# A change to a kernel

A Trainium2 kernel in Tile. Each change is traced through the code before it is run; then its result is given, and at the end why.

## The inputs

From the reference program:

~~~python
D_MODEL = 1024
BATCH = 1
SEQ = 1024
DEPTH = 1
HEAD_DIM = 64
N_HEADS_A = 8
N_HEADS_B = 8
N_HEADS = N_HEADS_A + N_HEADS_B
D_A = N_HEADS_A * HEAD_DIM
D_B = N_HEADS_B * HEAD_DIM
D_MIX = D_A + D_B
N_IDX_HEADS = 4
IDX_DIM = 64
TOPK_MAX = 256
DIL_PATTERNS = ((128, 1), (512, 4), (2048, 16))
BLOCK = 128
N_BUCKETS = 32
MAX_DISTANCE = 128
EPS = 1e-6
SPLITS = (D_A, D_A, D_A, D_A, N_IDX_HEADS * IDX_DIM, IDX_DIM, N_IDX_HEADS, D_B, D_B, D_B, D_B)
D_IN = sum(SPLITS)
kernel_name = "hybrid_dsa_dilated_parallel_heads"
_drawn_inputs = setup_inputs
def setup_inputs(seed: int = 0) -> dict:
    key = jax.random.key(seed)
    ks = jax.random.split(key, 9)
    x = jax.random.normal(ks[0], (BATCH, SEQ, D_MODEL), jnp.float32)
    norm_gain = 1.0 + 0.02 * jax.random.normal(ks[1], (DEPTH, D_MODEL), jnp.float32)
    w_in = jax.random.normal(ks[2], (DEPTH, D_MODEL, D_IN), jnp.float32) * D_MODEL ** -0.5
    w_out = jax.random.normal(ks[3], (DEPTH, D_MIX, D_MODEL), jnp.float32) * D_MIX ** -0.5
    rel_bias = 0.1 * jax.random.normal(ks[4], (N_BUCKETS, N_HEADS), jnp.float32)
    q_norm_a = 1.0 + 0.02 * jax.random.normal(ks[5], (DEPTH, HEAD_DIM), jnp.float32)
    k_norm_a = 1.0 + 0.02 * jax.random.normal(ks[6], (DEPTH, HEAD_DIM), jnp.float32)
    q_norm_b = 1.0 + 0.02 * jax.random.normal(ks[7], (DEPTH, HEAD_DIM), jnp.float32)
    k_norm_b = 1.0 + 0.02 * jax.random.normal(ks[8], (DEPTH, HEAD_DIM), jnp.float32)
    return {"x": x, "norm_gain": norm_gain, "w_in": w_in, "w_out": w_out, "rel_bias": rel_bias,
            "q_norm_a": q_norm_a, "k_norm_a": k_norm_a, "q_norm_b": q_norm_b, "k_norm_b": k_norm_b}
def setup_inputs(seed=0):
    import zlib
    import numpy as np
    out = dict(_drawn_inputs(seed))
    spreads = {}
    factors = {'norm_gain': 8.0,
     'rel_bias': 8.0,
     'q_norm_a': 8.0,
     'k_norm_a': 8.0,
     'q_norm_b': 8.0,
     'k_norm_b': 8.0}
    for name, (base, spread) in spreads.items():
        noise = np.random.default_rng([zlib.crc32(name.encode()), seed]).standard_normal(out[name].shape)
        drawn = base * np.exp(spread * noise) if base else spread * noise
        out[name] = __import__('jax').numpy.asarray(drawn.astype(out[name].dtype))
    for name, factor in factors.items():
        out[name] = (out[name] * factor).astype(out[name].dtype)
    return out
~~~

## The kernel

This version passes the check below.

~~~python
import math
from contextlib import ExitStack
import numpy as np
import concourse.bass as bass
import concourse.tile as tile
from concourse import mybir
from concourse._compat import with_exitstack
F32 = mybir.dt.float32
F32R = mybir.dt.float32r
BF16 = mybir.dt.bfloat16
I16 = mybir.dt.int16
I32 = mybir.dt.int32
U16 = mybir.dt.uint16
AF = mybir.ActivationFunctionType
OP = mybir.AluOpType
AX = mybir.AxisListType
S = 1024
D = 1024
P = 128
NB = S // P
KT = D // P
HD = 64
NPAIR = 8
TOPK = 256
EPS = 1e-6
NEG = -1e30
FILL = -3e38
IDXC = 324
ROWL = 1152
ORDER = [4, 5, 6, 7, 0, 1, 2, 3]
CFG = dict(
    w=9, raw=3, praw=2, kst=3, q=4, v=5, g=5, qT=2, T=2, L=6, pt=2, s=2, proj=2, ptp=2, o=1, tr=1,
    qhl=1, kb=1, f2=3, wpos=0, kdel=(7.5, 13, 16), gw=(7, 8, 7, 8, 8, 8, 9, 9), goff=5, lead=2, late=6,
    outa=3, sq=0.4, qt=0.9, sel=((0, [2, 3], -8, 34), (0, [4, 5, 6], -6, 29), (1, [7], -4, 30)),
    as_=0.5, ab=0.5, at=0.3, gpos=0.7, ahead=1, c0=4, ik=0.3, iq=0.3, is_=0.4,
)
@with_exitstack
def kernel_body(ctx: ExitStack, tc: tile.TileContext, xT, x, w_idx, w_pair, w_out, gain,
                       rel_bias, onehot, lnn, qna, kna, qnb, knb, out):
    nc = tc.nc
    PSUM = bass.MemoryType.PSUM
    cp = ctx.enter_context(tc.tile_pool(name="const", bufs=1))
    sm = ctx.enter_context(tc.tile_pool(name="small", bufs=4))
    xp = ctx.enter_context(tc.tile_pool(name="xT", bufs=1))
    wp = ctx.enter_context(tc.tile_pool(name="w", bufs=1))
    ps = ctx.enter_context(tc.tile_pool(name="ps", bufs=1, space=PSUM))
    dr = ctx.enter_context(tc.tile_pool(name="dr", bufs=1, space=bass.MemoryType.DRAM))
    def f32(ap):
        return ap.bitcast(F32)
    rg = ctx.enter_context(tc.tile_pool(name="rings", bufs=1, side="right"))
    left = ExitStack()
    p1 = left.enter_context(tc.tile_pool(name="p1", bufs=1))
    marks = []
    now = [0.0]
    def mark(ins):
        marks.append((now[0], ins))
    def pace(ins):
        old = [m for m in marks if m[0] <= now[0] - CFG["ahead"]]
        if old:
            tc.add_manual_dep(ins.ins, old[-1][1].ins.name,
                              mybir.DependencyInfo(mybir.DependencyClass.NoSync, mybir.DependencyReason.DATA),
                              reason="pace")
    def load_w_kt(src, eng=None):
        hi = wp.tile([P, 512], F32R, name="wh", tag="wh", bufs=CFG["w"])
        lo = wp.tile([P, 512], F32R, name="wl", tag="wl", bufs=CFG["w"])
        raw = wp.tile([P, 512], F32, name="raw", tag="raw", bufs=CFG["raw"])
        nc.sync.dma_start(raw, src)
        nc.scalar.copy(hi, raw)
        (eng or nc.gpsimd).tensor_tensor(lo, raw, f32(hi), OP.subtract)
        return hi, lo
    turn = [0]
    def stage(shape):
        turn[0] ^= 1
        return wp.tile(shape, F32, name="stage", tag=("wl", "wh")[turn[0]], bufs=CFG["w"])
    def load_wi_kt(src):
        raw = stage([P, IDXC])
        nc.sync.dma_start(raw, src)
        return raw
    def split_wi_kt(kt):
        raw = Wi[kt]
        hi = p1.tile([P, IDXC], F32R, name="wih", tag="wih", bufs=KT)
        lo = p1.tile([P, IDXC], F32R, name="wil", tag="wil", bufs=KT)
        nc.scalar.copy(hi, raw)
        (nc.vector if kt % 2 else nc.gpsimd).tensor_tensor(lo, raw, f32(hi), OP.subtract)
        Wi[kt] = hi, lo
    gt = cp.tile([P, KT], F32, name="gt")
    nc.sync.dma_start(gt, gain)
    Wi = []
    Wi.append(load_wi_kt(w_idx[0]))
    jp = p1.tile([P, P], F32, name="jp", tag="jp", bufs=1)
    nc.gpsimd.iota(jp, pattern=[[1, P]], base=0, channel_multiplier=-1, allow_small_or_imprecise_dtypes=True)
    identr = cp.tile([P, P], F32R, name="identr")
    nc.vector.tensor_scalar(identr, jp, 0.0, None, op0=OP.is_equal)
    identf = f32(identr)
    mhalf = cp.tile([P, 8], F32, name="mhalf")
    nc.vector.memset(mhalf, -0.5)
    rr = cp.tile([P, NB], F32, name="rr")
    sc = {i: cp.tile([P, (i + 1) * P], F32, name=f"sc{i}") for i in range(2, NB)}
    xh, xl, xtok, xraw = {}, {}, {}, {}
    def load_x(tb):
        xraw[tb] = [stage([P, 4, P]) for j in range(2)]
        for j in range(2):
            n = 2 if tb == 0 and j == 0 else 4
            for a in range(0, 4, n):
                nc.sync.dma_start(xraw[tb][j][:, a:a + n, :], xT[tb, :, 4 * j + a:4 * j + a + n, :])
    def load_tok(tb):
        xtok[tb] = [stage([P, 512]) for j in range(2)]
        for j in range(2):
            nc.sync.dma_start(xtok[tb][j], x[tb * P:(tb + 1) * P, 512 * j:512 * j + 512])
    def split_x(tb, j):
        if j == 0:
            xh[tb] = xp.tile([P, KT, P], F32R, name=f"xh{tb}", tag=f"xh{tb}", bufs=1)
            xl[tb] = xp.tile([P, KT, P], F32R, name=f"xl{tb}", tag=f"xl{tb}", bufs=1)
        n = 2 if tb == 0 and j == 0 else 4
        for a in range(0, 4, n):
            js = slice(4 * j + a, 4 * j + a + n)
            h, l, raw = xh[tb][:, js, :], xl[tb][:, js, :], xraw[tb][j][:, a:a + n, :]
            nc.vector.tensor_tensor(raw, raw, gt[:, js].unsqueeze(2).to_broadcast([P, n, P]), OP.mult)
            nc.scalar.copy(h, raw)
            nc.gpsimd.tensor_tensor(l, raw, f32(h), OP.subtract)
    def row_scale(tb):
        m2 = sm.tile([P, 2], F32, name="m2", tag="m2")
        for j, xt in enumerate(xtok[tb]):
            nc.scalar.activation(xt, xt, AF.Square, accum_out=m2[:, j:j + 1])
        ms = sm.tile([P, 1], F32, name="ms", tag="ms")
        nc.vector.tensor_tensor(ms, m2[:, 0:1], m2[:, 1:2], OP.add)
        nc.vector.tensor_scalar(ms, ms, 1.0 / D, EPS, OP.mult, OP.add)
        nc.gpsimd.tensor_tensor(rr[:, tb:tb + 1], ms, mhalf[:, 0:1], OP.pow)
    def dup_hi(t, h):
        return t.rearrange("p h (a d) -> p h a d", d=HD)[:, :h, 0:3:2, :]
    kist = p1.tile([P, S], F32R, name="kist", tag="kist", bufs=1)
    ihl = {}
    def indexer_proj(tb, W):
        st = {}
        def group(kt):
            if kt == 0:
                st["pp"] = ps.tile([P, 512], F32, name="pi", tag="ptp", bufs=CFG["ptp"])
            pp = st["pp"][:, :IDXC]
            hi, lo = W[kt]
            nc.tensor.matmul(pp, xh[tb][:, kt, :], hi, start=(kt == 0), stop=False)
            nc.tensor.matmul(pp, xh[tb][:, kt, :], lo, start=False, stop=False)
            nc.tensor.matmul(pp, xl[tb][:, kt, :], hi, start=False, stop=(kt == KT - 1))
        def finish():
            pp = st["pp"]
            r = rr[:, tb:tb + 1]
            hl = p1.tile([P, 5, 192], F32R, name="ihl", tag="ihl", bufs=2)
            src = pp[:, :320].rearrange("p (h d) -> p h d", d=64)
            nc.scalar.activation(dup_hi(hl, 5), src.unsqueeze(2).to_broadcast([P, 5, 2, HD]), AF.Copy, scale=r)
            nc.vector.scalar_tensor_tensor(hl[:, :, 64:128], src, r, f32(hl[:, :, 0:64]), OP.mult, OP.subtract)
            wv = sm.tile([P, 4], F32, name="wv", tag="wv")
            nc.vector.tensor_scalar(wv, pp[:, 320:324], r, 1.0 / 16.0, OP.mult, OP.mult)
            ihl[tb] = hl, wv
        return [((j + 0.5) / KT, lambda j=j: group(j)) for j in range(KT)] + [(1.0, finish)]
    def indexer_score(tb):
        hl, wv = ihl[tb]
        qs = {}
        def kpart():
            pk = ps.tile([P, 512], F32R, name="pk", tag="o", bufs=CFG["o"])
            nc.tensor.transpose(pk[:, 0:P], hl[:, 4, 0:P], identr)
            nc.scalar.copy(kist[:, tb * P:(tb + 1) * P], f32(pk[:, 0:P]))
        def qpart(g):
            pq = ps.tile([P, 512], F32R, name="pq", tag="o", bufs=CFG["o"])
            for j in range(2):
                t = hl[:, 2 * g + j, :]
                nc.tensor.transpose(pq[:, (2 * j) * P:(2 * j + 1) * P], t[:, 0:128], identr)
                nc.tensor.transpose(pq[:, (2 * j + 1) * P:(2 * j + 2) * P], t[:, 64:192], identr)
            qt = p1.tile([P, 2, 2, P], F32R, name="qit", tag="qit", bufs=2)
            nc.scalar.copy(qt.rearrange("p a b c -> p (a b c)"), f32(pq))
            qs[g] = qt
        def part(c0, h):
            w = min(512, (tb + 1) * P - c0)
            acc = sc[tb][:, c0:c0 + w]
            qt = qs[h // 2]
            sp = ps.tile([P, 512], F32, name="sp", tag="s", bufs=CFG["s"])
            nc.tensor.matmul(sp[:, :w], qt[:, h % 2, 0, :], kist[:, c0:c0 + w], start=True, stop=False)
            nc.tensor.matmul(sp[:, :w], qt[:, h % 2, 1, :], kist[:, c0:c0 + w], start=False, stop=True)
            if h == 0:
                nc.vector.tensor_scalar(acc, sp[:, :w], 0.0, wv[:, 0:1], OP.max, OP.mult)
            else:
                rl = wp.tile([P, 512], F32, name="rl", tag="raw", bufs=CFG["raw"])
                nc.scalar.activation(rl[:, :w], sp[:, :w], AF.Relu)
                nc.vector.scalar_tensor_tensor(acc, rl[:, :w], wv[:, h:h + 1], acc, OP.mult, OP.add)
        def mask():
            dg = sc[tb][:, tb * P:(tb + 1) * P]
            nc.gpsimd.affine_select(dg, dg, pattern=[[-1, P]], compare_op=OP.is_ge, fill=FILL, base=0, channel_multiplier=1)
        ev = [(CFG["ik"], kpart)]
        if tb >= 2:
            ev += [(CFG["iq"], lambda: qpart(0)), (CFG["iq"] + 0.1, lambda: qpart(1))]
            parts = [(c0, h) for h in range(4) for c0 in range(0, (tb + 1) * P, 512)]
            a = CFG["is_"]
            ev += [(a + (0.98 - a) * (j + 0.3) / len(parts), lambda c0=c0, h=h: part(c0, h)) for j, (c0, h) in enumerate(parts)]
            ev.append((0.99, mask))
        return ev
    def select_mask(i, t, need):
        w = (i + 1) * P
        s = sc[i]
        e, c = scratch(BF16), scratch(I16)
        nc.vector.tensor_scalar(e[:, :w], s, t, None, OP.is_equal)
        nc.vector.tensor_tensor_scan(c[:, :w], e[:, :w], e[:, :w], 0.0, OP.add, OP.add)
        nc.vector.scalar_tensor_tensor(e[:, :w], c[:, :w], need, e[:, :w], OP.is_gt, OP.mult)
        nc.vector.scalar_tensor_tensor(s, s, t, e[:, :w], OP.is_lt, OP.max)
        nc.vector.tensor_scalar(s, s, NEG, None, OP.mult)
    def selector(blocks):
        n = len(blocks)
        thr = cp.tile([P, n], I32, name=f"thr{blocks[0]}")
        cnt = cp.tile([P, n], F32, name=f"cnt{blocks[0]}")
        rej = cp.tile([P, n], I32, name=f"rej{blocks[0]}")
        need = cp.tile([P, n], F32, name=f"need{blocks[0]}")
        def count(j, op, scalar):
            w = (blocks[j] + 1) * P
            nc.vector.tensor_scalar(junk(w), sc[blocks[j]], scalar, None, op, OP.add, accum_out=cnt[:, j:j + 1])
        def update(b):
            if b == 31:
                nc.vector.tensor_scalar(rej, cnt, float(TOPK), -1.0, OP.is_lt, OP.mult)
                nc.vector.tensor_scalar(thr, rej, 1 << 30, None, OP.bitwise_xor)
                return
            nc.vector.tensor_scalar(rej, cnt, float(TOPK), float(1 << b), OP.is_lt, OP.mult)
            if b > 0:
                nc.vector.scalar_tensor_tensor(thr, rej, 1 << (b - 1), thr, OP.bitwise_xor, OP.bitwise_xor)
            else:
                nc.vector.tensor_tensor(thr, rej, thr, OP.bitwise_xor)
        steps = []
        for b in range(31, -1, -1):
            for j in range(n):
                steps.append(lambda j=j, b=b: count(j, OP.is_ge, 0.0 if b == 31 else f32(thr[:, j:j + 1])))
            steps.append(lambda b=b: update(b))
        for j in range(n):
            steps.append(lambda j=j: count(j, OP.is_gt, f32(thr[:, j:j + 1])))
        steps.append(lambda: nc.vector.tensor_scalar(need, cnt, -2.0, 2.0 * TOPK, OP.mult, OP.add))
        for j in range(n):
            steps.append(lambda j=j: select_mask(blocks[j], f32(thr[:, j:j + 1]), need[:, j:j + 1]))
        return steps
    def act_selector(i):
        w = (i + 1) * P
        key = sc[i].bitcast(I32)
        hi = sc[i].bitcast(I16).rearrange("p (n t) -> p n t", t=2)[:, :, 1]
        lo = sc[i].bitcast(U16).rearrange("p (n t) -> p n t", t=2)[:, :, 0]
        bias = cp.tile([P, 1], F32, name=f"abias{i}")
        sgn = cp.tile([P, 1], F32, name=f"asgn{i}")
        rej = cp.tile([P, 1], F32, name=f"arej{i}")
        thr = cp.tile([P, 1], F32, name=f"athr{i}")
        need = cp.tile([P, 1], F32, name=f"aneed{i}")
        def order(c0):
            c1 = min(c0 + 512, w)
            nc.vector.tensor_scalar(sc[i][:, c0:c1], sc[i][:, c0:c1], 0.0, None, OP.add)
            m = scratch(I32)[:, :c1 - c0]
            nc.vector.tensor_scalar(m, key[:, c0:c1], 31, 0x7FFFFFFF, OP.arith_shift_right, OP.bitwise_and)
            nc.vector.tensor_tensor(key[:, c0:c1], key[:, c0:c1], m, OP.bitwise_xor)
        def start(first):
            nc.vector.memset(bias, first)
        def count(src):
            jk = scratch(BF16)
            nc.scalar.activation(jk[:, :w], src, AF.Sign, bias=bias, accum_out=sgn)
        def update(b):
            nc.vector.tensor_scalar(rej, sgn, float(2 * TOPK - w), float(1 << b), OP.is_lt, OP.mult)
            if b:
                nc.vector.scalar_tensor_tensor(bias, bias, -float(1 << (b - 1)), rej, OP.add, OP.add)
            else:
                nc.vector.scalar_tensor_tensor(thr, bias, -0.5, rej, OP.add, OP.add)
        def join(c0):
            c1 = min(c0 + 512, w)
            m = scratch(F32)[:, :c1 - c0]
            nc.vector.tensor_scalar(m, hi[:, c0:c1], thr, 65536.0, OP.add, OP.mult)
            nc.vector.tensor_tensor(sc[i][:, c0:c1], m, lo[:, c0:c1], OP.add)
        def over():
            nc.vector.tensor_scalar(thr, thr, -1.0, None, OP.mult)
            nc.vector.tensor_scalar(junk(w), sc[i], thr, None, OP.is_gt, OP.add, accum_out=sgn)
            nc.vector.tensor_scalar(need, sgn, -2.0, 2.0 * TOPK, OP.mult, OP.add)
        steps = [lambda c0=c0: order(c0) for c0 in range(0, w, 512)]
        for half in range(2):
            steps.append(lambda half=half: start(-32767.5 if half else 0.5))
            for b in range(15, -1, -1):
                steps.append(lambda half=half: count(sc[i] if half else hi))
                steps.append(lambda b=b: update(b))
            if half == 0:
                steps += [lambda c0=c0: join(c0) for c0 in range(0, w, 512)]
        steps += [over, lambda: select_mask(i, thr, need)]
        return steps
    rowd = dr.tile([16, ROWL], F32, name="rowd")
    rowt = {}
    def load_rows():
        rowt["rb"] = cp.tile([32, 16], F32, name="rb")
        nc.sync.dma_start(rowt["rb"], rel_bias)
        negr = p1.tile([16, P], F32, name="negr", tag="jp", bufs=1)
        nc.vector.memset(negr, NEG)
        nc.sync.dma_start(rowd[:, S:S + P], negr)
        for c in range(2):
            oh = rg.tile([32, 512], F32, name="oh", tag="praw", bufs=CFG["praw"])
            nc.sync.dma_start(oh, onehot[:, 512 * c:512 * c + 512])
            ln = stage([16, 512])
            nc.sync.dma_start(ln, lnn[:, 512 * c:512 * c + 512])
            rowt[c] = oh, ln
    def build_rows(c):
        oh, ln = rowt[c]
        pb = ps.tile([P, 512], F32, name="pb", tag="proj", bufs=CFG["proj"])
        nc.tensor.matmul(pb[:16, :], rowt["rb"], oh, start=True, stop=True)
        nc.vector.tensor_tensor(ln, ln, pb[:16, :], OP.add)
        nc.sync.dma_start(rowd[:, 512 * c:512 * c + 512], ln)
    def load_T(head):
        t = sb.tile([P, S], F32, name="T", tag="T", bufs=CFG["T"])
        sk = dr.tile([P, ROWL + 1], F32, name=f"skew{head}")
        row = rowd[head:head + 1, :]
        nc.sync.dma_start(sk[:, :ROWL], bass.AP(tensor=row.tensor, offset=row.offset, ap=[[0, P], [1, ROWL]]))
        base = sk[0:1, 127:128]
        nc.sync.dma_start(t, bass.AP(tensor=base.tensor, offset=base.offset, ap=[[ROWL, P], [1, S]]))
        return t
    gk = {}
    def head_gains():
        for nm, a, b in (("a", qna, kna), ("b", qnb, knb)):
            ga = p1.tile([P, HD], F32, name=f"gq{nm}", tag="gq", bufs=1)
            gb = cp.tile([P, HD], F32, name=f"gk{nm}")
            nc.sync.dma_start(ga, bass.AP(tensor=a.tensor, offset=a.offset, ap=[[0, P], [1, HD]]))
            nc.sync.dma_start(gb, bass.AP(tensor=b.tensor, offset=b.offset, ap=[[0, P], [1, HD]]))
            nc.vector.scalar_tensor_tensor(gb, gb, HD ** -0.5, ga, OP.mult, OP.mult)
            gk[nm] = gb
    class Pair:
        pass
    def make_pair(i):
        p = Pair()
        p.i, p.n = i, ORDER[i]
        p.is_a = p.n < 4
        p.eng = nc.vector if i >= CFG["late"] else nc.gpsimd
        p.q, p.v, p.g, p.k, p.W, p.T, p.hl = {}, {}, {}, {}, {}, {}, {}
        p.duo = [{} for _ in range(NB // 2)]
        return p
    class Item:
        pass
    def proj_item(p, tb):
        it = Item()
        st = {}
        duo, j = p.duo[tb // 2], tb % 2
        def group(kt):
            if kt == 0:
                st["pp"] = ps.tile([P, 512], F32, name="pp", tag="proj", bufs=CFG["proj"])
            pp = st["pp"]
            hi, lo = p.W[kt]
            pace(nc.tensor.matmul(pp, xh[tb][:, kt, :], hi, start=(kt == 0), stop=False))
            nc.tensor.matmul(pp, xh[tb][:, kt, :], lo, start=False, stop=False)
            nc.tensor.matmul(pp, xl[tb][:, kt, :], hi, start=False, stop=(kt == KT - 1))
        def finish():
            if j == 1:
                duo["raw"] = rg.tile([P, 2, 8, HD], F32, name="praw", tag="praw", bufs=CFG["praw"])
            raw = duo["raw"]
            nc.scalar.activation(raw[:, j].rearrange("p h d -> p (h d)"), st["pp"], AF.Copy, scale=rr[:, tb:tb + 1])
            if j == 1:
                return
            sq = rg.tile([P, 2, 4, HD], F32, name="sq", tag="sq", bufs=1)
            nc.scalar.activation(sq, raw[:, :, :4, :], AF.Square)
            ss = sm.tile([P, 8], F32, name="ss", tag="ss")
            nc.vector.tensor_reduce(ss, sq.rearrange("p b h d -> p (b h) d"), AX.X, OP.add)
            nc.vector.tensor_scalar(ss, ss, 1.0 / HD, EPS, OP.mult, OP.add)
            mu = sm.tile([P, 2, 4], F32, name="mu", tag="mu")
            nc.gpsimd.tensor_tensor(mu.rearrange("p b h -> p (b h)"), ss, mhalf, OP.pow)
            v = rg.tile([P, 2, 4, HD], F32R, name="v", tag="v", bufs=CFG["v"])
            nc.scalar.copy(v[:, :, 0:4:3, :], raw[:, :, 4:6, :])
            p.eng.tensor_tensor(v[:, :, 1:3, :], raw[:, :, 4:6, :], f32(v[:, :, 0:4:3, :]), OP.subtract)
            p.v[tb // 2] = v
            th = rg.tile([P, 2, 2, HD], F32, name="th", tag="sq", bufs=1)
            nc.scalar.activation(th, raw[:, :, 6:8, :], AF.Tanh, scale=0.5)
            g = rg.tile([P, 2, 2, HD], F32, name="g", tag="g", bufs=CFG["g"])
            nc.vector.scalar_tensor_tensor(g.rearrange("p b h d -> p b (h d)"), th.rearrange("p b h d -> p b (h d)"), 1.0,
                                           raw[:, :, 6:8, :].rearrange("p b h d -> p b (h d)"), OP.add, OP.mult)
            p.g[tb // 2] = g
            kk = raw[:, :, 2:4, :]
            gb = gk["a" if p.is_a else "b"]
            p.eng.tensor_tensor(kk, kk, gb.unsqueeze(1).unsqueeze(1).to_broadcast([P, 2, 2, HD]), OP.mult)
            duo["mu"] = mu
        def finish2():
            if j == 1:
                return
            raw, mu = duo["raw"], duo["mu"]
            kk = raw[:, :, 2:4, :]
            p.eng.tensor_tensor(kk, kk, mu[:, :, 2:4].unsqueeze(3).to_broadcast([P, 2, 2, HD]), OP.mult)
            k = rg.tile([P, 2, 2, P], F32R, name="k", tag="ktok", bufs=CFG["kb"])
            nc.scalar.copy(k[:, :, :, 0:64], kk)
            p.eng.tensor_tensor(k[:, :, :, 64:128], kk, f32(k[:, :, :, 0:64]), OP.subtract)
            duo["k"] = k
            q = rg.tile([P, 2, 2, HD], F32, name="q", tag="q", bufs=CFG["q"])
            p.eng.tensor_tensor(q, raw[:, :, 0:2, :], mu[:, :, 0:2].unsqueeze(3).to_broadcast([P, 2, 2, HD]), OP.mult)
            p.q[tb // 2] = q
        def later():
            if j == 1:
                return
            pk = ps.tile([P, 2, 2, P], F32R, name="pk", tag="tr", bufs=CFG["tr"])
            for b in range(2):
                for h in range(2):
                    nc.tensor.transpose(pk[:, h, b, :], duo["k"][:, b, h, :], identr)
            s, o = tb // 4, (tb % 4) * P
            if s not in p.k:
                p.k[s] = rg.tile([P, 2, 512], F32R, name="kst", tag="kst", bufs=CFG["kst"])
            nc.scalar.copy(p.k[s][:, :, o:o + 2 * P], f32(pk.rearrange("p h b t -> p h (b t)")))
        it.groups = [lambda kt=kt: group(kt) for kt in range(KT)]
        def weight(kt):
            if kt not in p.W:
                p.W[kt] = load_w_kt(w_pair[p.n, kt], nc.vector if p.i >= CFG["late"] and kt % 2 else None)
        it.finish, it.finish2, it.later = finish, finish2, later
        it.tb = tb
        it.pre = lambda: None
        it.weights = [lambda kt=kt: weight(kt) for kt in range(KT)] if tb == NB - 1 else []
        return it
    mixh_d = dr.tile([NB, P, NPAIR, P], F32, name="mixh_d")
    mixl_d = dr.tile([NB, P, NPAIR, P], F32, name="mixl_d")
    class Unit:
        pass
    def chunks_of(qb):
        return list(range(0, (qb + 1) * P, 512))
    def split_q(p, s):
        q = p.q[s].rearrange("p b h d -> p (b h) d")
        hl = sb.tile([P, 4, 192], F32R, name="qhl", tag="qhl", bufs=CFG["qhl"])
        nc.scalar.copy(dup_hi(hl, 4), q.unsqueeze(2).to_broadcast([P, 4, 2, HD]))
        p.eng.tensor_tensor(hl[:, :, 64:128], q, f32(hl[:, :, 0:64]), OP.subtract)
        p.hl[2 * s] = p.hl[2 * s + 1] = hl
    def transpose_q(p, s):
        hl = p.hl[2 * s]
        for qb in (2 * s + 1, 2 * s):
            pq = ps.tile([P, 512], F32R, name="pq", tag="tr", bufs=CFG["tr"])
            for h in range(2):
                t = hl[:, 2 * (qb % 2) + h, :]
                nc.tensor.transpose(pq[:, (2 * h) * P:(2 * h + 1) * P], t[:, 0:128], identr)
                nc.tensor.transpose(pq[:, (2 * h + 1) * P:(2 * h + 2) * P], t[:, 64:192], identr)
            qt = sb.tile([P, 2, 2, P], F32R, name="qt", tag="qT", bufs=CFG["qT"])
            nc.scalar.copy(qt.rearrange("p a b c -> p (a b c)"), f32(pq))
            p.hl[qb] = qt
    class Block:
        pass
    def make_unit(p, s, h, blk):
        u = Unit()
        u.p, u.s, u.h, u.blk = p, s, h, blk
        L, mns = {}, {}
        def scores(qb, ci, last):
            nk = (qb + 1) * P
            col0 = S - P - P * qb
            c0 = 512 * ci
            w = min(512, nk - c0)
            if qb not in mns:
                mns[qb] = [sm.tile([P, 2], F32, name="mn", tag="mn"), 0]
            mn, done = mns[qb]
            sp = ps.tile([P, 512], F32, name="sp", tag="s", bufs=CFG["s"])
            qt = p.hl[qb]
            kk = p.k[ci][:, h, :w]
            mark(nc.tensor.matmul(sp[:, :w], qt[:, h, 0, :], kk, start=True, stop=False))
            nc.tensor.matmul(sp[:, :w], qt[:, h, 1, :], kk, start=False, stop=True)
            l = sb.tile([P, 512], F32, name="L", tag="L", bufs=CFG["L"])
            bias = p.T[h][:, col0 + c0:col0 + c0 + w]
            if p.is_a and qb >= 2:
                nc.gpsimd.tensor_tensor(l[:, :w], bias, sc[qb][:, c0:c0 + w], OP.add)
                bias = l[:, :w]
            nc.vector.tensor_tensor_reduce(l[:, :w], sp[:, :w], bias, -1.0,
                                           3e38 if done == 0 else mn[:, done - 1:done],
                                           OP.add, OP.min, mn[:, done:done + 1])
            mns[qb][1] = done + 1
            L[qb, ci] = l
            if last:
                j = qb - 2 * s
                for c in range(len(chunks_of(qb))):
                    w = min(512, nk - 512 * c)
                    l = L[qb, c][:, :w]
                    nc.scalar.activation(l, l, AF.Exp, bias=mn[:, done:done + 1], scale=-1.0,
                                         accum_out=blk.den[:, j, h, c:c + 1])
        u.S = []
        for qb in (2 * s + 1, 2 * s):
            cs = list(range(len(chunks_of(qb))))[::-1]
            for c in cs:
                u.S.append(lambda qb=qb, c=c, last=(c == cs[-1]): scores(qb, c, last))
        T = {}
        def pt(kp):
            t = ps.tile([P, 512], F32, name="pt", tag="ptp", bufs=CFG["ptp"])
            slots = [(2 * kp, 2 * s), (2 * kp, 2 * s + 1)]
            slots += [(2 * kp + 1, 2 * s), (2 * kp + 1, 2 * s + 1)] if kp < s else [(2 * kp + 1, 2 * s + 1)]
            for si, (kb, qb) in enumerate(slots):
                o = (kb % 4) * P
                mark(nc.tensor.transpose(t[:, si * P:(si + 1) * P], L[qb, kb // 4][:, o:o + P], identf))
            w = len(slots) * P
            th = sb.tile([P, 512], F32R, name="pth", tag="pth", bufs=CFG["pt"])
            tl = sb.tile([P, 512], F32R, name="ptl", tag="ptl", bufs=CFG["pt"])
            nc.scalar.copy(th[:, :w], t[:, :w])
            nc.vector.tensor_tensor(tl[:, :w], t[:, :w], f32(th[:, :w]), OP.subtract)
            T[kp] = th, tl
        def pv(kp):
            if kp == 0 and h == 0:
                blk.po = ps.tile([P, 2, 256], F32, name="po", tag="o", bufs=CFG["o"])
            po = blk.po
            for j in range(2):
                vv = p.v[kp][:, j, 2 * h:2 * h + 2, :].rearrange("p a b -> p (a b)")
                for n, t in enumerate(T[kp]):
                    if j and kp == s:
                        nc.tensor.matmul(po[:, h, 128:256], vv, t[:, 256:384], start=False, stop=(n == 1))
                    else:
                        nc.tensor.matmul(po[:, h, :], vv, t[:, 256 * j:256 * j + 256],
                                         start=(kp == 0 and j == 0 and n == 0), stop=False)
        u.B = []
        for kp in range(s + 1):
            u.B.append(lambda kp=kp: pt(kp))
            if kp:
                u.B.append(lambda kp=kp: pv(kp - 1))
        u.B.append(lambda: pv(s))
        return u
    def make_gate(p, s, blk):
        if s >= 2:
            nc.vector.tensor_tensor(blk.den[:, :, :, 0], blk.den[:, :, :, 0], blk.den[:, :, :, 1], OP.add)
        rd = sm.tile([P, 2, 2], F32, name="rd", tag="rd")
        nc.vector.reciprocal(rd, blk.den[:, :, :, 0])
        blk.g2 = sb.tile([P, 2, 2, HD], F32, name="g2", tag="g2", bufs=1)
        p.eng.tensor_tensor(blk.g2, p.g[s], rd.unsqueeze(3).to_broadcast([P, 2, 2, HD]), OP.mult)
    def combine(p, s, blk):
        po = blk.po
        pg = ps.tile([P, 512], F32, name="pg", tag="tr", bufs=CFG["tr"])
        for j in range(2):
            nc.tensor.transpose(pg[:, j * P:(j + 1) * P], blk.g2[:, j].rearrange("p h d -> p (h d)"), identf)
        mx = sb.tile([P, 256], F32, name="mx", tag="g2", bufs=1)
        nc.scalar.copy(mx[0:64, :], po[64:128, 0, :])
        nc.scalar.copy(mx[64:128, :], po[0:64, 1, :])
        nc.vector.tensor_tensor(mx[0:64, :], mx[0:64, :], po[0:64, 0, :], OP.add)
        nc.vector.tensor_tensor(mx[64:128, :], mx[64:128, :], po[64:128, 1, :], OP.add)
        nc.vector.scalar_tensor_tensor(mx, mx, 0.5, pg[:, :256], OP.mult, OP.mult)
        mh = sb.tile([P, 256], F32R, name="mh", tag="mh", bufs=1)
        ml = sb.tile([P, 256], F32R, name="ml", tag="ml", bufs=1)
        nc.scalar.copy(mh, mx)
        nc.gpsimd.tensor_tensor(ml, mx, f32(mh), OP.subtract)
        for d, t in ((mixh_d, mh), (mixl_d, ml)):
            nc.sync.dma_start(d[2 * s:2 * s + 2, :, p.n, :].rearrange("b p t -> p b t"),
                              f32(t).rearrange("p (b t) -> p b t", t=P))
    part = dr.tile([S, D], F32, name="part")
    Wo = {}
    def out_item(tb, k0, src, dst):
        it = Item()
        st = {}
        def group(half, j):
            if j == 0 and half == 0:
                st["xr"] = rg.tile([P, 2, 512], F32, name="xr", tag="praw", bufs=CFG["praw"])
                nc.sync.dma_start(st["xr"].rearrange("p a b -> p (a b)"), src[tb * P:(tb + 1) * P, :])
            if j == 0:
                st["pp"] = ps.tile([P, 512], F32, name="pp", tag="proj", bufs=CFG["proj"])
            m, pp = st["m"], st["pp"]
            hi, lo = Wo[half, k0 + j]
            pace(nc.tensor.matmul(pp, m[0][:, j, :], hi, start=(j == 0), stop=False))
            nc.tensor.matmul(pp, m[0][:, j, :], lo, start=False, stop=False)
            nc.tensor.matmul(pp, m[1][:, j, :], hi, start=False, stop=(j == 3))
            if j == 3:
                xr = st["xr"][:, half]
                nc.vector.tensor_tensor(xr, xr, pp, OP.add)
                nc.sync.dma_start(dst[tb * P:(tb + 1) * P, 512 * half:512 * half + 512], xr)
        def pre():
            st["m"] = [xp.tile([P, 4, P], F32R, name="mo", tag=f"{t}{tb}", bufs=1) for t in ("xh", "xl")]
            nc.gpsimd.dma_start(st["m"][0], mixh_d[tb, :, k0:k0 + 4, :])
            nc.gpsimd.dma_start(st["m"][1], mixl_d[tb, :, k0:k0 + 4, :])
        it.pre = pre
        it.groups = [lambda half=half, j=j: group(half, j) for half in range(2) for j in range(4)]
        def weight(half, j):
            Wo[half, k0 + j] = load_w_kt(w_out[half, k0 + j], nc.vector if k0 == 0 and j % 2 else None)
        it.weights = [lambda half=half, j=j: weight(half, j) for half in range(2) for j in range(4)] if tb == NB - 1 else []
        it.finish = it.finish2 = it.later = lambda: None
        it.tb = tb
        return it
    load_x(0)
    for kt in range(1, KT):
        Wi.append(load_wi_kt(w_idx[kt]))
    load_tok(0)
    for tb in range(1, NB):
        load_x(tb)
        load_tok(tb)
    load_rows()
    head_gains()
    for j in range(2):
        split_x(0, j)
        for kt in range(4 * j, 4 * j + 4):
            split_wi_kt(kt)
    pairs = [make_pair(i) for i in range(NPAIR)]
    down = list(range(NB - 1, -1, -1))
    C = []
    for p in pairs:
        C += [proj_item(p, tb) for tb in down]
    C += [out_item(tb, 4, x, part) for tb in down]
    while len(C) < NB * (NPAIR + 1) + CFG["lead"] - 8 + CFG["outa"]:
        C.append(None)
    C += [out_item(tb, 0, part, out) for tb in down]
    units = []
    for p in pairs:
        for s in range(3, -1, -1):
            blk = Block()
            blk.p, blk.s = p, s
            for h in range(2):
                units.append(make_unit(p, s, h, blk))
    def unit(k):
        return units[k] if 0 <= k < len(units) else None
    phase = {}
    waste = cp.tile([P, S], mybir.dt.int8, name="waste")
    def junk(w):
        return waste[:, :w]
    def scratch(dt):
        n = 1024 if dt in (BF16, I16) else 512
        if "sb" in phase:
            return sb.tile([P, n], dt, name="jk", tag="L", bufs=CFG["L"])
        return p1.tile([P, n], dt, name="jk", tag="jk", bufs=1)
    sels = [((act_selector(b[0]) if act else selector(b)), (lo, hi)) for act, b, lo, hi in CFG["sel"]]
    def idx_events(tb):
        ev = []
        for t in (2 * tb + 1, 2 * tb + 2):
            if t < NB:
                p = 0.1 + 0.5 * ((t - 1) % 2)
                ev += [(p, lambda t=t: split_x(t, 0)), (p + 0.25, lambda t=t: split_x(t, 1))]
        for t in (2 * tb, 2 * tb + 1):
            if t < NB:
                ev.append((0.3 + 0.4 * (t % 2), lambda t=t: row_scale(t)))
        if tb < NB:
            ev += indexer_proj(tb, Wi)
        if tb:
            ev += indexer_score(tb - 1)
        if tb in (3, 4):
            ev.append((0.95, lambda: build_rows(tb - 3)))
        return ev
    k0 = -NB - CFG["lead"] - CFG["c0"]
    stream = []
    for n, it in enumerate(C):
        if it is None:
            continue
        t = 8 * n
        stream += [(t + j + 0.5, g) for j, g in enumerate(it.groups)]
        stream += [(t - 8 + j + CFG["wpos"], g) for j, g in enumerate(it.weights)]
        stream += [(t - 4, it.pre), (t + 8, it.finish), (t + 8 + CFG["f2"], it.finish2),
                   (t + 8 + CFG["kdel"][min(it.tb, 2)], it.later)]
    stream.sort(key=lambda e: e[0])
    share = [0]
    for w in CFG["gw"]:
        share.append(share[-1] + w * 64.0 / sum(CFG["gw"]))
    def place(k):
        if 0 <= k <= len(units):
            return 8 * (NB + CFG["lead"]) + CFG["goff"] + 64 * (k // 8) + share[k % 8]
        if k < 0:
            return 8 * (NB + CFG["lead"] + k) + CFG["goff"] * max(0, 1 + k / 4)
        return place(len(units)) + 8 * (k - len(units))
    def run_slot(k):
        ev = []
        if k - k0 <= NB:
            ev += idx_events(k - k0)
        g0, g1 = place(k), place(k + 1)
        while stream and stream[0][0] < g1:
            t, f = stream.pop(0)
            ev.append(((t - g0) / (g1 - g0), f))
        att = []
        u = unit(k - 1)
        if u and u.h == 1:
            att.append(lambda: combine(u.p, u.s, u.blk))
        w = unit(k + 2)
        if w and w.h == 0:
            for h in range(2):
                if h not in w.p.T:
                    ev.append((0.0, lambda h=h: w.p.T.__setitem__(h, load_T(2 * w.p.n + h))))
            ev.append((CFG["sq"], lambda: split_q(w.p, w.s)))
            ev.append((CFG["qt"], lambda: transpose_q(w.p, w.s)))
        a = []
        un = unit(k + 1)
        if un:
            if un.h == 0:
                un.blk.den = sm.tile([P, 2, 2, 2], F32, name="den", tag="den")
            a = list(un.S)
        v = unit(k)
        b = list(v.B) if v else []
        if v and v.h == 1:
            b.insert(int(len(b) * CFG["gpos"]), lambda: make_gate(v.p, v.s, v.blk))
        att += [g for _, g in sorted([((j + CFG["as_"]) / len(a), g) for j, g in enumerate(a)] +
                                     [((j + CFG["ab"]) / len(b), g) for j, g in enumerate(b)], key=lambda t: t[0])]
        ev += [((j + CFG["at"]) / len(att), g) for j, g in enumerate(att)]
        for st, (lo, hi) in sels:
            if lo <= k < hi:
                ss = st[len(st) * (k - lo) // (hi - lo):len(st) * (k + 1 - lo) // (hi - lo)]
                ev += [((j + 0.6) / len(ss), g) for j, g in enumerate(ss)]
        for e in sorted(ev, key=lambda t: t[0]):
            now[0] = k + e[0]
            e[1]()
    k = k0
    while stream or k <= len(units):
        if k == k0 + NB + 1:
            left.close()
            sb = ctx.enter_context(tc.tile_pool(name="sb", bufs=1, reuse_waits="tile"))
            phase["sb"] = sb
        run_slot(k)
        k += 1
def _buckets():
    d = np.arange(S)
    df = np.maximum(d, 1).astype(np.float32)
    large = 16 + (np.log(df / np.float32(16)) / math.log(8.0) * 16).astype(np.int32)
    return np.where(d < 16, d, np.minimum(large, 31))
def _layout(inputs):
    c = np.ascontiguousarray
    x = np.asarray(inputs["x"])[0]
    w_in = np.asarray(inputs["w_in"])[0]
    w_out = np.asarray(inputs["w_out"])[0]
    d = np.arange(S)[::-1]
    bk = _buckets()[d]
    onehot = (np.arange(32)[:, None] == bk[None, :]).astype(np.float32)
    cntn = (d <= 128).astype(int) + ((d % 4 == 0) & (d <= 512)) + (d % 16 == 0)
    row = np.where(cntn > 0, np.log(np.maximum(cntn, 1)), NEG).astype(np.float32)
    lnn = np.zeros((16, S), np.float32)
    lnn[8:] = row
    cols = []
    for n in range(NPAIR):
        if n < 4:
            base = [0, 512, 1024, 1536]
            o = 128 * n
        else:
            base = [2372, 2884, 3396, 3908]
            o = 128 * (n - 4)
        cols.append(np.concatenate([np.arange(b + o, b + o + 128) for b in base]))
    w_pair = np.stack([w_in[:, cc].reshape(KT, P, 512) for cc in cols])
    return {
        "xT": c(x.T.reshape(KT, P, NB, P).transpose(2, 1, 0, 3)),
        "x": c(x),
        "w_idx": c(w_in[:, 2048:2372].reshape(KT, P, IDXC)),
        "w_pair": c(w_pair),
        "w_out": c(w_out.reshape(KT, P, 2, 512).transpose(2, 0, 1, 3)),
        "gain": c(np.asarray(inputs["norm_gain"])[0].reshape(KT, P).T),
        "rel_bias": c(np.asarray(inputs["rel_bias"])),
        "onehot": onehot,
        "lnn": lnn,
        "qna": c(np.asarray(inputs["q_norm_a"])[0]),
        "kna": c(np.asarray(inputs["k_norm_a"])[0]),
        "qnb": c(np.asarray(inputs["q_norm_b"])[0]),
        "knb": c(np.asarray(inputs["k_norm_b"])[0]),
    }
def kernel(**inputs):
    import concourse.bacc as _bacc
    from concourse.bass_utils import run_bass_kernel_spmd as _run
    nc = _bacc.Bacc("TRN2", target_bir_lowering=False, num_devices=1)
    arrays, args = {}, []
    for name, a in _layout(inputs).items():
        arrays[f"in_{name}_dram"] = a
        args.append(nc.dram_tensor(f"in_{name}_dram", a.shape, mybir.dt.from_np(a.dtype), kind="ExternalInput").ap())
    args.append(nc.dram_tensor("out_0_dram", (S, D), F32, kind="ExternalOutput").ap())
    with tile.TileContext(nc, schedule_with_timeline_sim=True) as tc:
        kernel_body(tc, *args)
    r = _run(nc, [arrays], core_ids=[0])
    return np.asarray(r.results[0]["out_0_dram"]).reshape(1, S, D)
~~~

## The check

Each version is built for the chip and then run in the instruction-level simulator with its race detector on. The run must end, and the outputs must be finite and agree with the reference within bounds. A version can fail by a data race, a semaphore race, a deadlock, NaN or inf, wrong values, a read of memory that it has not written, or a refusal by the build. The simulator fills memory that was never written with NaN and refuses most reads of bytes that still belong to an earlier tile. Tile gives a tile its slot at its first write; tiles of one tag take their slots in the order in which the code first writes them, while other ready work may be reordered; a deadlock over slots is found when the kernel is built.

## Change 1, to the kernel above

~~~diff
--- before.py
+++ after.py
@@ -31,7 +31,7 @@
 CFG = dict(
     w=9, raw=3, praw=2, kst=3, q=4, v=5, g=5, qT=2, T=2, L=6, pt=2, s=2, proj=2, ptp=2, o=1, tr=1,
     qhl=1, kb=1, f2=3, wpos=0, kdel=(7.5, 13, 16), gw=(7, 8, 7, 8, 8, 8, 9, 9), goff=5, lead=2, late=6,
-    outa=3, sq=0.4, qt=0.9, sel=((0, [2, 3], -8, 34), (0, [4, 5, 6], -6, 29), (1, [7], -4, 30)),
+    outa=3, sq=0.4, qt=0.9, sel=(([2, 3, 4], (-9, 18, 23, 32)), ([5, 6, 7], (-6, 20, 24, 29))), ask=24,
     as_=0.5, ab=0.5, at=0.3, gpos=0.7, ahead=1, c0=4, ik=0.3, iq=0.3, is_=0.4,
 )
 @with_exitstack
@@ -200,82 +200,105 @@
         nc.vector.scalar_tensor_tensor(e[:, :w], c[:, :w], need, e[:, :w], OP.is_gt, OP.mult)
         nc.vector.scalar_tensor_tensor(s, s, t, e[:, :w], OP.is_lt, OP.max)
         nc.vector.tensor_scalar(s, s, NEG, None, OP.mult)
-    def selector(blocks):
-        n = len(blocks)
-        thr = cp.tile([P, n], I32, name=f"thr{blocks[0]}")
-        cnt = cp.tile([P, n], F32, name=f"cnt{blocks[0]}")
-        rej = cp.tile([P, n], I32, name=f"rej{blocks[0]}")
-        need = cp.tile([P, n], F32, name=f"need{blocks[0]}")
-        def count(j, op, scalar):
-            w = (blocks[j] + 1) * P
-            nc.vector.tensor_scalar(junk(w), sc[blocks[j]], scalar, None, op, OP.add, accum_out=cnt[:, j:j + 1])
-        def update(b):
-            if b == 31:
-                nc.vector.tensor_scalar(rej, cnt, float(TOPK), -1.0, OP.is_lt, OP.mult)
-                nc.vector.tensor_scalar(thr, rej, 1 << 30, None, OP.bitwise_xor)
-                return
-            nc.vector.tensor_scalar(rej, cnt, float(TOPK), float(1 << b), OP.is_lt, OP.mult)
-            if b > 0:
-                nc.vector.scalar_tensor_tensor(thr, rej, 1 << (b - 1), thr, OP.bitwise_xor, OP.bitwise_xor)
-            else:
-                nc.vector.tensor_tensor(thr, rej, thr, OP.bitwise_xor)
+    class Search:
+        pass
+    def search(blocks):
+        g = Search()
+        g.blocks, n = blocks, len(blocks)
+        for nm, dt in (("thr", I32), ("rej", I32), ("top", I32), ("cnt", F32), ("up", F32), ("res", F32), ("need", F32), ("bad", F32)):
+            setattr(g, nm, cp.tile([P, n], dt, name=f"{nm}{blocks[0]}"))
+        g.y8 = cp.tile([P, n, 8], F32, name=f"y8{blocks[0]}")
+        return g
+    def count(g, j, op, scalar, cnt):
+        b = g.blocks[j]
+        nc.vector.tensor_scalar(junk((b + 1) * P), sc[b], scalar, None, op, OP.add, accum_out=cnt[:, j:j + 1])
+    def update(g, b):
+        if b == 31:
+            nc.vector.tensor_scalar(g.rej, g.cnt, float(TOPK), -1.0, OP.is_lt, OP.mult)
+            nc.vector.tensor_scalar(g.thr, g.rej, 1 << 30, None, OP.bitwise_xor)
+            return
+        nc.vector.tensor_scalar(g.rej, g.cnt, float(TOPK), float(1 << b), OP.is_lt, OP.mult)
+        if b > 0:
+            nc.vector.scalar_tensor_tensor(g.thr, g.rej, 1 << (b - 1), g.thr, OP.bitwise_xor, OP.bitwise_xor)
+        else:
+            nc.vector.tensor_tensor(g.thr, g.rej, g.thr, OP.bitwise_xor)
+    def bit_steps(g, bits):
         steps = []
-        for b in range(31, -1, -1):
+        for b in bits:
+            for j in range(len(g.blocks)):
+                steps.append(lambda j=j, b=b: count(g, j, OP.is_ge, 0.0 if b == 31 else f32(g.thr[:, j:j + 1]), g.cnt))
+            steps.append(lambda b=b: update(g, b))
+        return steps
+    def upper_steps(g):
+        return bit_steps(g, range(31, 15, -1))
+    def read_steps(g):
+        n = len(g.blocks)
+        def edge():
+            nc.vector.tensor_scalar(g.top, g.thr, 0x7FFF, None, OP.bitwise_xor)
+        def largest(j, c0):
+            b = g.blocks[j]
+            c1 = min(c0 + 512, (b + 1) * P)
+            y = scratch(F32)[:, :c1 - c0]
+            t = f32(g.top[:, j:j + 1])
+            nc.vector.tensor_scalar(y, sc[b][:, c0:c1], t, FILL, OP.is_gt, OP.mult)
+            nc.vector.tensor_tensor(y, y, sc[b][:, c0:c1], OP.add)
+            nc.vector.max(g.y16[:, j, c0 // 64:c0 // 64 + 8], y)
+        def pick():
+            for j, b in enumerate(g.blocks):
+                if (b + 1) * P > 512:
+                    nc.vector.max(g.y8[:, j, :], g.y16[:, j, :])
+            nc.vector.tensor_scalar(g.up, g.up, -1.0, float(TOPK), OP.mult, OP.add)
+            nc.vector.tensor_scalar(g.up, g.up, 8.0, None, OP.min)
             for j in range(n):
-                steps.append(lambda j=j, b=b: count(j, OP.is_ge, 0.0 if b == 31 else f32(thr[:, j:j + 1])))
-            steps.append(lambda b=b: update(b))
+                nc.vector.scalar_tensor_tensor(g.y8[:, j, :], ranks, g.up[:, j:j + 1], g.y8[:, j, :], OP.is_equal, OP.mult)
+            nc.vector.tensor_reduce(g.res, g.y8, AX.X, OP.add)
+        def proof():
+            nc.vector.tensor_scalar(g.bad, g.bad, float(TOPK), None, OP.is_lt)
+            nc.vector.tensor_scalar(g.up, g.need, float(TOPK), None, OP.is_ge)
+            nc.vector.tensor_tensor(g.bad, g.bad, g.up, OP.add)
+        g.y16 = cp.tile([P, n, 16], F32, name=f"y16{g.blocks[0]}")
+        steps = [edge]
         for j in range(n):
-            steps.append(lambda j=j: count(j, OP.is_gt, f32(thr[:, j:j + 1])))
-        steps.append(lambda: nc.vector.tensor_scalar(need, cnt, -2.0, 2.0 * TOPK, OP.mult, OP.add))
+            steps.append(lambda j=j: count(g, j, OP.is_gt, f32(g.top[:, j:j + 1]), g.up))
+            for c0 in range(0, (g.blocks[j] + 1) * P, 512):
+                steps.append(lambda j=j, c0=c0: largest(j, c0))
+        steps.append(pick)
         for j in range(n):
-            steps.append(lambda j=j: select_mask(blocks[j], f32(thr[:, j:j + 1]), need[:, j:j + 1]))
+            steps.append(lambda j=j: count(g, j, OP.is_ge, g.res[:, j:j + 1], g.bad))
+            steps.append(lambda j=j: count(g, j, OP.is_gt, g.res[:, j:j + 1], g.need))
+        steps.append(proof)
         return steps
-    def act_selector(i):
-        w = (i + 1) * P
-        key = sc[i].bitcast(I32)
-        hi = sc[i].bitcast(I16).rearrange("p (n t) -> p n t", t=2)[:, :, 1]
-        lo = sc[i].bitcast(U16).rearrange("p (n t) -> p n t", t=2)[:, :, 0]
-        bias = cp.tile([P, 1], F32, name=f"abias{i}")
-        sgn = cp.tile([P, 1], F32, name=f"asgn{i}")
-        rej = cp.tile([P, 1], F32, name=f"arej{i}")
-        thr = cp.tile([P, 1], F32, name=f"athr{i}")
-        need = cp.tile([P, 1], F32, name=f"aneed{i}")
-        def order(c0):
-            c1 = min(c0 + 512, w)
-            nc.vector.tensor_scalar(sc[i][:, c0:c1], sc[i][:, c0:c1], 0.0, None, OP.add)
-            m = scratch(I32)[:, :c1 - c0]
-            nc.vector.tensor_scalar(m, key[:, c0:c1], 31, 0x7FFFFFFF, OP.arith_shift_right, OP.bitwise_and)
-            nc.vector.tensor_tensor(key[:, c0:c1], key[:, c0:c1], m, OP.bitwise_xor)
-        def start(first):
-            nc.vector.memset(bias, first)
-        def count(src):
-            jk = scratch(BF16)
-            nc.scalar.activation(jk[:, :w], src, AF.Sign, bias=bias, accum_out=sgn)
-        def update(b):
-            nc.vector.tensor_scalar(rej, sgn, float(2 * TOPK - w), float(1 << b), OP.is_lt, OP.mult)
-            if b:
-                nc.vector.scalar_tensor_tensor(bias, bias, -float(1 << (b - 1)), rej, OP.add, OP.add)
-            else:
-                nc.vector.scalar_tensor_tensor(thr, bias, -0.5, rej, OP.add, OP.add)
-        def join(c0):
-            c1 = min(c0 + 512, w)
-            m = scratch(F32)[:, :c1 - c0]
-            nc.vector.tensor_scalar(m, hi[:, c0:c1], thr, 65536.0, OP.add, OP.mult)
-            nc.vector.tensor_tensor(sc[i][:, c0:c1], m, lo[:, c0:c1], OP.add)
-        def over():
-            nc.vector.tensor_scalar(thr, thr, -1.0, None, OP.mult)
-            nc.vector.tensor_scalar(junk(w), sc[i], thr, None, OP.is_gt, OP.add, accum_out=sgn)
-            nc.vector.tensor_scalar(need, sgn, -2.0, 2.0 * TOPK, OP.mult, OP.add)
-        steps = [lambda c0=c0: order(c0) for c0 in range(0, w, 512)]
-        for half in range(2):
-            steps.append(lambda half=half: start(-32767.5 if half else 0.5))
-            for b in range(15, -1, -1):
-                steps.append(lambda half=half: count(sc[i] if half else hi))
-                steps.append(lambda b=b: update(b))
-            if half == 0:
-                steps += [lambda c0=c0: join(c0) for c0 in range(0, w, 512)]
-        steps += [over, lambda: select_mask(i, thr, need)]
+    def ask(groups):
+        n = sum(len(g.blocks) for g in groups)
+        bad = cp.tile([P, n], F32, name="bad")
+        o = 0
+        for g in groups:
+            nc.vector.tensor_copy(bad[:, o:o + len(g.blocks)], g.bad)
+            o += len(g.blocks)
+        pf = ps.tile([P, 512], F32, name="pf", tag="tr", bufs=CFG["tr"])
+        nc.tensor.matmul(pf[:1, :n], ranks[:, 0:1], bad, start=True, stop=True)
+        flag["f"] = cp.tile([1, 1], F32, name="flagf")
+        flag["i"] = cp.tile([1, 1], I32, name="flag")
+        nc.vector.tensor_reduce(flag["f"], pf[0:1, :n], AX.X, OP.add)
+        nc.vector.tensor_copy(flag["i"], flag["f"])
+    def otherwise(groups):
+        with tc.tile_critical():
+            r = nc.vector.value_load(flag["i"][0:1, 0:1])
+            with nc.vector.If(r > 0):
+                for g in groups:
+                    for st in bit_steps(g, range(15, -1, -1)):
+                        st()
+                    nc.vector.tensor_copy(g.res, f32(g.thr))
+                    for j in range(len(g.blocks)):
+                        count(g, j, OP.is_gt, g.res[:, j:j + 1], g.need)
+    def mask_steps(g):
+        steps = [lambda: nc.vector.tensor_scalar(g.need, g.need, -2.0, 2.0 * TOPK, OP.mult, OP.add)]
+        for j in reversed(range(len(g.blocks))):
+            steps.append(lambda j=j: select_mask(g.blocks[j], g.res[:, j:j + 1], g.need[:, j:j + 1]))
         return steps
+    flag = {}
+    ranks = cp.tile([P, 8], F32, name="ranks")
+    nc.gpsimd.iota(ranks, pattern=[[1, 8]], base=1, channel_multiplier=0, allow_small_or_imprecise_dtypes=True)
     rowd = dr.tile([16, ROWL], F32, name="rowd")
     rowt = {}
     def load_rows():
@@ -589,10 +612,12 @@
         return waste[:, :w]
     def scratch(dt):
         n = 1024 if dt in (BF16, I16) else 512
-        if "sb" in phase:
-            return sb.tile([P, n], dt, name="jk", tag="L", bufs=CFG["L"])
-        return p1.tile([P, n], dt, name="jk", tag="jk", bufs=1)
-    sels = [((act_selector(b[0]) if act else selector(b)), (lo, hi)) for act, b, lo, hi in CFG["sel"]]
+        return sb.tile([P, n], dt, name="jk", tag="L", bufs=CFG["L"])
+    sels = []
+    groups = [search(b) for b, _ in CFG["sel"]]
+    for g, (_, (a, b, c, d)) in zip(groups, CFG["sel"]):
+        sels += [(upper_steps(g), (a, b)), (read_steps(g), (b, c)), (mask_steps(g), (c + 2, d))]
+    sels += [([lambda: ask(groups)], (CFG["ask"], CFG["ask"] + 1)), ([lambda: otherwise(groups)], (CFG["ask"] + 1, CFG["ask"] + 2))]
     def idx_events(tb):
         ev = []
         for t in (2 * tb + 1, 2 * tb + 2):
~~~

### Trace

1. Diff in order.
   - `CFG["sel"]`: three entries become two groups, `[2,3,4]` at (-9,18,23,32) and `[5,6,7]` at (-6,20,24,29), plus `ask=24`.
   - `selector` and `act_selector` are removed. `search` adds eight `[P,3]` tiles and `y8 [P,3,8]` per group, in `cp`.
   - `count`, `update`, `bit_steps` and `upper_steps` run bits 31 to 16 on `sc`, `waste` and `thr`.
   - `read_steps` adds `y16 [P,3,16]`, takes top-8 lists, picks a rank and makes a proof.
   - `ask` uses a PSUM tile of tag `tr` and the tiles `bad`, `flagf` and `flag`. `otherwise` is a critical section with a branch on Vector.
   - `mask_steps` applies `select_mask`. `ranks` is an iota tile.
   - `scratch` always uses `sb` tag `L`. `sels` is rebuilt.

2. Windows against the writers of `sc`: is a block counted before it is scored? `k0 = -8-2-4 = -14`. `indexer_score(tb-1)` runs in slot `k0+tb`, so block 4 is finished at 0.99 of slot -9 and block 7 at 0.99 of slot -6. Group 0 has 16*(3+1) = 64 upper steps over 27 slots. Slot -9 takes steps 0 and 1, which are blocks 2 and 3; block 4 is step 2, in slot -8. Group 1 has 64 steps over 26 slots. Slot -6 takes blocks 5 and 6; block 7 follows in slot -5. Each block is emitted after its `mask`, so this closes.

3. Does `scratch` run before `sb` exists? `sb` opens at `k0+9 = -5`. Upper steps use only `junk`. `largest` runs from slot 18 and `select_mask` from 25. Closed.

4. Space, in bytes per partition, small tiles rounded to 32.
   - `xT`: 16*4096 = 65536. `w`: 18432+18432+6144 = 43008.
   - `rings`: 8192+2048+10240+5120+2048+4096+12288 = 44032.
   - `sb`: 3072+4096+8192+12288+4096+4096+3*1024 = 38912. `sm`: 8 tags*4*32 = 1024.
   - `cp` without selector tiles: 16896+512+1024+512+64+96 = 19104. New small tiles: 2*(256+96+192)+4*32 = 1216.
   - The sum is 212832, against about 208 KiB. It just fits. The `p1` phase is lower than the `sb` phase. PSUM tags still total 8 banks.

5. Bit arithmetic after bit 16. For a nonnegative threshold `thr` is U|0x8000; xor 0x7FFF gives U|0xFFFF, the top of the bucket. For a negative one the start is 0xBFFFFFFF, so `thr` ends U|0x7FFF and `top` is U|0x0000, again the largest value of the bucket. Rows of blocks 2 to 7 have at least 257 unmasked entries, so the 256th largest is real. `up = count(> top)`, and the wanted rank is 256-up, clipped to 8. The value scheme is sound.

6. `largest`, by hand. It writes `nc.vector.max(g.y16[:, j, c0 // 64:c0 // 64 + 8], y)`, with `c0` 0 or 512, so columns 0:8 and 8:16 of `y16`. The first operation multiplies `is_gt` by FILL and the next adds `s`; both stay finite. For block 2 (w = 384) and block 3 (w = 512), `range(0, w, 512)` gives only `c0 = 0`, so one list, in `y16[:, j, 0:8]`. For block 4 (w = 640) both halves are written.

7. `pick`: who writes `y8` before its first read? The merge is `if (b + 1) * P > 512: nc.vector.max(g.y8[:, j, :], g.y16[:, j, :])`. Group 0: block 2, 384 > 512 is false; block 3, 512 > 512 is false; block 4, 640 is true. Only `y8[:, 2, :]` is written. Next comes `scalar_tensor_tensor(g.y8[:, j, :], ranks, g.up[:, j:j+1], g.y8[:, j, :], OP.is_equal, OP.mult)` for j = 0, 1, 2. At j = 0 it reads `y8[:, 0, :]`, 8 floats on 128 partitions.

8. Could another line have filled them? `search` only allocates `y8`; there is no memset. `largest` names `y16` in every call. `bit_steps`, `edge` and `count` never touch `y8`. So `y8[:, 0:2, :]` has no writer at all before that read. Group 1 has blocks 5, 6 and 7, all above 512, and is clean.

9. Does the fallback save it? With the NaN fill, `res` becomes NaN for blocks 2 and 3, `count(is_ge)` gives 0, `bad` becomes 1, and `otherwise` would redo the low bits from `thr`, which is intact. So final values might be recovered, but the read of unwritten bytes has already happened in `pick`, and the check counts it as a failure. It lies on every schedule, since no ordering supplies a writer.

10. `ask` and `otherwise`. `ranks[:, 0:1]` is 1.0 on every partition (`base=1`), so the fp32 matmul sums `bad` into `pf[:1,:6]`, and Vector reads PSUM legally. Group 1 finishes its proof in slot 23, `ask` is in 24 and `otherwise` in 25. Group 0 masks start in slot 25, but 4*1//7 = 0 steps fall there, so the first is in slot 26. Inside the critical section `count` writes `cnt` and `update` reads it on the same engine. The Trainium skill's VectorE page says a back-to-back read-after-write without a semaphore can be stale. Whether the critical section places such waits is not printed. It stays open, and comes later than step 7.

11. Masks against attention: A pairs start at unit 32, scored in slot 31 for blocks 7 and 6, masked by slot 28. Block 4 is first in the reversed group 0 and is done well before slot 33. Closed.

12. Weighing: windows, space, bit logic and mask timing close. The read of `y8[:, 0:2, :]` for blocks 2 and 3 has no writer, is certain, and comes before the only other open place, the branch body. The forecast is failure by a read of memory never written; the same bytes would otherwise show up as NaN along the way.

Verdict before the run: it reads memory that it has not written, or goes out of bounds (chance of passing: 5 in 100).

### Result

The version read memory that it had not written, or went out of bounds.

~~~text
RuntimeError: Attempt to read data for sbuf tensor y82_256 (id: 96) accessed memory that's uninitialized
~~~

## Trying a fix

Steps 7 and 8 found this fault. The message's `y82_256` is likely the tile named `y8{blocks[0]}` with `blocks[0]` = 2, so group 0; 256 and `id: 96` are likely labels. A single-chunk block's list must land in `y8`; blocks 2 and 3 have only `y16`.

~~~diff
--- before.py
+++ after.py
@@ -243,5 +243,6 @@
             nc.vector.tensor_scalar(y, sc[b][:, c0:c1], t, FILL, OP.is_gt, OP.mult)
             nc.vector.tensor_tensor(y, y, sc[b][:, c0:c1], OP.add)
-            nc.vector.max(g.y16[:, j, c0 // 64:c0 // 64 + 8], y)
+            wide = (b + 1) * P > 512
+            nc.vector.max(g.y16[:, j, c0 // 64:c0 // 64 + 8] if wide else g.y8[:, j, :], y)
         def pick():
             for j, b in enumerate(g.blocks):
~~~

Blocks 2 and 3 now write all eight `y8` columns from their only chunk, and the merge in `pick` still fills the wider blocks, so every read has a writer. No tile or instruction is added, so the space is unchanged. The open risk is step 10: the Vector instructions inside `tc.tile_critical()` may race, which the first fault could have hidden. That risk is smaller than the chance of a clean run. Chance of passing: 81 in 100.

The patched version passed the check.

The run confirms that the read of `y8` now has a writer for every block, and that the rest of the change passes with it; the patched version was not run on a chip. The patch cures the fault: it sends the complete list of a single-chunk block to the tile that `pick` reads, adds no instruction and gives up no part of the change. The run does not show whether the branch body in `otherwise` executed.

## Why change 1 failed

The bytes that a Vector instruction reads, as here, must be written first, on every path that reaches the read, and allocating a tile writes nothing. The rule comes from the check's statement, which fills unwritten memory with NaN and fails such a read. Before the change the search in `selector` had no such gap: `count` wrote a column of `cnt` for each of its blocks, whatever its width, before `update` read it.

On a chip (not run) the stale bytes would be multiplied by the `is_equal` result and summed into `res`, so the rank values of blocks 2 and 3 would be lost. A wrong `res` that is not NaN fails the count proof, since only the 256th largest value has at least 256 entries at or above it and fewer than 256 above it; the `otherwise` branch is then meant to rebuild `res` from `thr`. How the chip compares a NaN there is not shown.

The trace in hindsight. Steps 7 and 8 decided it, and they hold.

Step 9 says "`bad` becomes 1" and speaks of the NaN fill making `res` NaN; the run stopped at the read, so that was not run. Step 5's "wanted rank is 256-up, clipped to 8" matches the code.

Step 3 says "`select_mask` from 25", which is false: 25 is only where the window of group 0's mask steps begins. The first step of each group, in slot 26, only rescales `need`, and the first `select_mask` is emitted in slot 27, for block 7. The step's conclusion stands, since `sb` opens at slot -5.

Step 4's sum rests on the builder's padding and the pool sizes; the build did reach simulation, so the space doubt is settled. Step 10 left the waits inside the critical section open. The first result does not reach them. The patched version keeps that branch and passed the check, which does not show that the body ran and settles nothing about the chip.

To carry over. When a change splits a result between a per-chunk tile and a merged tile with a size guard on the merge, run the guard for the smallest and the boundary sizes and name the writer of the merged tile in each case.
